# A change to a kernel

A Trainium2 kernel in raw Bass. Each change is traced through the code before it is run; then its result is given, and at the end why.

## The inputs

From the reference program:

~~~python
D_MODEL = 2048
BATCH = 1
SEQ = 512
DEPTH = 1
DEC_BATCH = 8
DEC_SEQ = 1
PAST_LEN = 256
PAGE_SIZE = 128
H_ATT = 8
DK_ATT = 64
DV_ATT = 128
H_RNN = 8
DK_RNN = 128
DV_RNN = 128
D_ATT = H_ATT * DV_ATT
D_RNN = H_RNN * DV_RNN
D_MIX = D_ATT + D_RNN
QK_ATT_W = H_ATT * 2 * DK_ATT
RNN_K_W = H_RNN * DK_RNN
IN_WIDTHS = (QK_ATT_W, QK_ATT_W, D_ATT, RNN_K_W, RNN_K_W, D_RNN, D_RNN)
D_IN = QK_ATT_W * 2 + D_ATT + RNN_K_W * 2 + D_RNN * 2
D_FF = 5632
CONV_W = 3
D_PLE = 256
ROPE_THETA = 10000.0
EPS = 1e-6
Q_BLOCK = 128
RNN_CHUNK = 16
NEG_INF = -1e30
kernel_name = "hymba_diffattn_hgrn2_convffn_step"
~~~

The reference program's inputs, by name, type and shape:

~~~text
x_prompt: float32 [1, 512, 2048]
x_sample: float32 [8, 1, 2048]
p_prompt: float32 [1, 1, 512, 256]
p_sample: float32 [1, 8, 1, 256]
cache_k: float32 [1, 20, 128, 8, 128]
cache_v: float32 [1, 20, 128, 8, 128]
state_rnn: float32 [1, 8, 8, 128, 128]
state_ffn_conv: float32 [1, 8, 2, 5632]
page_table: int32 [8, 2]
norm_mix: float32 [1, 2048]
w_in: float32 [1, 2048, 7168]
q_norm: float32 [1, 64]
k_norm: float32 [1, 64]
lam_q1: float32 [1, 64]
lam_k1: float32 [1, 64]
lam_q2: float32 [1, 64]
lam_k2: float32 [1, 64]
att_out_norm: float32 [1, 128]
rnn_out_norm: float32 [1, 128]
lower_bounds: float32 [2, 1024]
w_out: float32 [1, 2048, 2048]
norm_ffn: float32 [1, 2048]
w_gate: float32 [1, 2048, 5632]
w_up: float32 [1, 2048, 5632]
conv_w: float32 [1, 3, 5632]
conv_b: float32 [1, 5632]
w_down: float32 [1, 5632, 2048]
norm_ple: float32 [1, 2048]
w_ple_gate: float32 [1, 2048, 2048]
w_ple_proj: float32 [1, 256, 2048]
~~~

## The kernel

This version passes the check below. Parts that the changes do not touch are left out, as marked.

~~~python
from contextlib import ExitStack
import numpy as np
import concourse.bass as bass
from concourse import mybir
F32 = mybir.dt.float32
F32R = mybir.dt.float32r
I32 = mybir.dt.int32
ALU = mybir.AluOpType
ACT = mybir.ActivationFunctionType
AX = mybir.AxisListType
P = 128
D = 2048
SEQ = 512
NS = 8
T = SEQ + NS
# ... lines 16 to 19 left out
HEADS = 8
DK = 64
PAGE = 128
PAGES = 2
NPG = NS * PAGES
# ... lines 25 to 31 left out
SUB = 32
SUBS = P // SUB
# ... lines 34 to 50 left out
C_RNN = C_OUT + KT
C_FFN = C_OUT + OUT_CHUNKS
# ... lines 53 to 77 stand in the diff
    def place(self, names):
        names = list(names) + (["pad"] if len(names) % 2 else [])
# ... lines 80 to 82 left out
        self.padded = names[-1] == "pad"
    def close(self, times):
        self.base = [b + times * self.per for b in self.start]
    def last(self, it):
        return 1, it * self.per + self.start[1]
# ... lines 88 to 94 left out
    def task(self, name, it=0):
        b, i = self.at[name]
        return b, it * self.per + (self.start[b] + i + 1)
ROWS_A = {"norm_mix": 0, "norm_ffn": 16, "norm_ple": 32, "lb0": 48, "lb1": 56, "q": 64, "k": 65, "att": 66, "rnn": 67}
# ... lines 99 to 117 left out
def constants():
# ... lines 119 to 124 left out
    swap = np.zeros((P, P), np.float32)
# ... lines 126 to 144 left out
    pad = np.zeros((P, NS, NS, 2), np.float32)
# ... lines 146 to 156 left out
def program(nc, a, o):
    ctx = ExitStack()
    early, heads, late = ExitStack(), ExitStack(), ExitStack()
# ... lines 160 to 174 left out
    sq_sum = sb("sq_sum", [P, T])
    sqx = sb("sqx", [P, 2, T])
    pad_out = sb("pad_out", [32, 1])
    def K(name):
        at, w = _K[name]
        return const[:, at:at + w] if at < NKEPT else tables[:, at - NKEPT:at - NKEPT + w]
    def vec(row, n=1):
        return vecs[:, row:row + n]
# ... lines 183 to 194 left out
    score = hb("score", [P, 2, SEQ])
    wgt = hb("wgt", [P, SEQ])
    wT = hb("wT", [P, 10, P])
    k_pages = hb("k_pages", [P, NPG, P])
    k_nat = hb("k_nat", [P, 5, P])
    v_nat = hb("v_nat", [P, 5, P])
    coef = hb("coef", [16, 1])
    lb = hb("lb", [P, HEADS])
    oml = hb("oml", [P, HEADS])
    lbt = hb("lbt", [P, 3, HEADS])
    gain_a = hb("gain_a", [P, 1])
# ... lines 206 to 213 stand in the diff
    row_sum = hb("row_sum", [P, 2])
    row_inv = hb("row_inv", [P, 2])
# ... lines 216 to 220 left out
    w_sum = hb("w_sum", [P, NPG])
# ... lines 222 to 226 left out
    oT = hb("oT", [P, T])
    mix_a = hb("mix_a", [P, T])
    mix_r = hb("mix_r", [P, T])
    r_o = hb("r_o", [P, T])
    r_g = r_o
    z_f = hb("z_f", [P, T])
    z_i = hb("z_i", [P, T])
    z_r = hb("z_r", [P, T])
    z_g = hb("z_g", [P, T])
    r_k = hb("r_k", [P, T])
# ... lines 237 to 240 left out
    r_qm = hb("r_qm", [P, SEQ])
# ... lines 242 to 246 left out
    i_nat = hb("i_nat", [P, 5, P])
    ks_nat = hb("ks_nat", [NS, P])
    kh_nat = hb("kh_nat", [P, 4, P])
    intra = hb("intra", [P, 4, P])
    state = hb("state", [P, BLOCKS_T, P])
    s_state = hb("s_state", [P, NS, P])
# ... lines 253 to 290 left out
    full = [sem(f"scratch{i}_full") for i in range(2)]
    free = [sem(f"scratch{i}_free") for i in range(2)]
    S = {}
    def flag(name):
        if name not in S:
            S[name] = sem(name)
        return S[name]
    def two(ap):
        return ap.rearrange("p (a b) -> p a b", a=2)
    def flat(ap):
        return ap.rearrange("p a b -> p (a b)")
    def m_wide(b):
        return M[b][:, :, 0:TH]
# ... lines 304 to 307 left out
    scratch = Scratch()
# ... lines 309 to 318 left out
        scratch.base = [0, 0]
# ... lines 320 to 322 left out
        for plan, (h0, h1) in zip(plans, spans):
# ... lines 324 to 339 left out
    def evacuated(name, h):
        blk = BLOCKS.index(name)
        g = blk % 2
        return g_sum[g], h * PER_HEAD[g] + (blk // 2 + 1)
    def read(name, it):
        b, v = scratch.task(name, it)
        return free[b], v
    block = ctx.enter_context(nc.Block())
    @block.sync
    def _(sp):
# ... lines 350 to 362 left out
        def setup():
# ... lines 364 to 385 left out
            for n, name in enumerate(("lam_q1", "lam_k1", "lam_q2", "lam_k2")):
                sp.dma_start(lamv[:, n, :], a[name].to_broadcast([P, DK])).then_inc(flag("lam_in"), 16)
# ... lines 388 to 402 left out
        def step(plan, it, h, r, pages):
            attention = any("ssq_q" in x for x in plan)
            recurrence = any("ssq_r" in x for x in plan)
            for s in range(HALVES):
                if attention and (not isinstance(h, int) or s >= 2 * EARLY_CHUNKS):
                    weights(h, s)
                if not attention and s % 2 == 0:
                    j = s // 2
                    if j >= 2:
                        load(C_OUT + j, j % 2, w_out, 0, KC, j * P)
                    if j == 2:
                        for k in range(HEADS - 1):
# ... lines 415 to 427 stand in the diff
                if attention and s == 18:
                    b, v = scratch.task("pages1", it)
                    sp.wait_ge(full[b], v)
# ... lines 431 to 440 stand in the diff
                setup()
                for n in range(NPG):
                    pages.append(sp.value_load(pages_sb[0:1, n:n + 1], min_val=0, max_val=a["cache_k"].shape[1] - 1))
            elif what == "heads":
                plan, h0, h1 = arg
                if h0 == 0:
                    step(plan, 0, 0, None, pages)
                elif h1 == HEADS:
# ... lines 449 to 454 left out
                    sp.wait_ge(flag("mix_a_out"), (HEADS - 1) * 16)
# ... lines 456 to 468 left out
            elif what == "out":
# ... lines 470 to 474 left out
                sp.wait_ge(flag("s_state_out"), HEADS * 16)
# ... lines 476 to 502 left out
            elif what == "ple":
                with sp.Fori(0, KT // 2) as m:
                    for j in range(6):
# ... lines 506 to 508 left out
                        else:
                            n = KT - 2 * GATE_TILES
                            load(c, j % 2, w_pg, 2 * GATE_TILES, n, col)
                            sp.dma_start(w_raw[:, j % 2, n:GATE_TILES, :], w_pp[:, :, bass.ds(col, P)]).then_inc(w_landed[j % 2], 16)
# ... lines 513 to 517 left out
    def _(pe):
# ... lines 519 to 523 left out
        def task(name, it, waits=(), counts=(), reads=()):
            b, v = scratch.task(name, it)
            if not isinstance(v, int) or v >= 2:
                pe.wait_ge(free[b], v - 1)
            others = [scratch.at[x][1] for x in reads if scratch.at[x][0] != b]
            if others:
                last = [x for x in reads if scratch.at[x] == (1 - b, max(others))][0]
                pe.wait_ge(*read(last, it))
            for f, n in waits:
                pe.wait_ge(flag(f), n)
            for sem_, n in counts:
                pe.wait_ge(sem_, n)
            return b
# ... lines 537 to 540 left out
        def wide(name, it, waits, lhsT, rhs):
            wide_into(task(name, it, waits), lhsT, rhs)
# ... lines 543 to 546 left out
        def small(name, it, h, r):
            n = None if h is None else h + 1
            m = None if r is None else r + 1
# ... lines 550 to 560 stand in the diff
                for y in range(8):
                    mm = turn(M[b][:, y // 4, (y % 4) * P:(y % 4 + 1) * P], k_pages[:, i * 8 + y, :], P)
                mm.then_inc(full[b], 1)
            elif name in ("v_nat", "k_nat", "i_nat"):
                if name == "v_nat":
                    b = task(name, it, [], [evacuated("v", h)])
# ... lines 567 to 608 left out
            elif name == "s_turn":
                b = task(name, it, [], (), ["s_out"])
                turn(M[b][:, 0, 0:NS], s_o[:, :], NS).then_inc(full[b], 1)
            elif name == "att_out":
                b = task(name, it, [], (), ["w2", "w3", "v_nat"])
                for i in range(4):
                    for j in range(i + 1):
# ... lines 616 to 622 stand in the diff
                    mm = turn(M[b][:, 0, j * P:(j + 1) * P], r_kh[:, j * P:(j + 1) * P], P)
                mm.then_inc(full[b], 1)
            elif name == "intra":
                b = task(name, it, [("r_km_done", m), ("r_qm_done", m)])
                for j in range(BLOCKS_T):
                    for i in range(SUBS):
# ... lines 629 to 656 left out
        def pad(it):
            if scratch.padded:
                b = task("pad", it)
                pe.matmul(M[b][0:32, 0, 0:64], ident[:, 0:32], ident[:, 0:64], start=True, stop=True).then_inc(full[b], 1)
        def step(plan, it, h, r):
            for s in range(HALVES):
                if h is not None:
                    j = s // 2
                    c = h * HEAD_CHUNKS + j
                    blk, g = j // 2, (j // 2) % 2
                    if s % 2 == 0:
                        split_ready(c)
                    if s % 4 == 0:
                        product_free(g, h * PER_HEAD[g] + blk // 2)
                    mm = part(g, j % 2, (s % 2) * 4, (s % 4) * 4, 4, s % 4 == 0, s % 4 == 3, act2,
                              ("act_lo_ready", (s % 4) * 4 + 1) if r is None and s < 4 else None)
                    if s % 2 == 1:
                        mm.then_inc(w_used, 1)
                if h is None:
                    n = s // 2
                    if s % 2 == 0:
                        split_ready(C_OUT + n)
                        product_free(n % 2, g_out[n % 2] + n // 2)
                    mm = part(n % 2, n % 2, (s % 2) * 4, (s % 2) * 4, 4, s % 2 == 0, s % 2 == 1, act2,
                              ("act_lo_ready", KT + 1 + (s % 2) * 4) if n == 0 else None)
                    if s % 2 == 1:
                        mm.then_inc(w_used, 1)
                if r is None and s == 4:
                    sum_of_squares(SUM_EARLY)
                    pe.wait_ge(flag("tables_in"), 16)
                for name in plan[s]:
                    small(name, it, h, r)
            pad(it)
# ... lines 690 to 694 left out
        def part(g, slot, j0, k0, n, first, last, x, wait_k=None, wait_last=None):
            return passes(G[g], slot, j0, k0, n, first, last, x, wait_k, wait_last)
        def passes(out, slot, j0, k0, n, first, last, x, wait_k=None, wait_last=None):
# ... lines 698 to 726 left out
        def visit(what, arg):
# ... lines 728 to 750 left out
            elif what == "heads":
                plan, h0, h1 = arg
# ... lines 753 to 844 left out
    def _(act):
# ... lines 846 to 850 left out
        def take(name, it, waits=()):
            b, v = scratch.task(name, it)
            act.wait_ge(full[b], v)
            for f, n in waits:
                act.wait_ge(flag(f), n)
# ... lines 856 to 886 stand in the diff
                func(kT[:, i * 4:(i + 1) * 4, 0:PAST], pages_view(b), ACT.Copy).then_inc(free[b], 1)
            elif name in ("k_nat", "v_nat"):
                dst, outs = (k_nat, ("k_prompt", "k_sample")) if name == "k_nat" else (v_nat, ("v_prompt", "v_sample"))
                b = take(name, it)
                if not isinstance(h, int):
                    act.wait_ge(flag(f"{name}_out"), h * 32)
                act.activation(dst[:, 0:4, :], M[b][:, 0, :].rearrange("p (j d) -> p j d", j=4), ACT.Copy)
                act.activation(dst[0:NS, 4, :], M[b][0:NS, 1, 0:P], ACT.Copy).then_inc(free[b], 1)
                act.wait_ge(free[b], scratch.task(name, it)[1])
                pr = o[outs[0]][0, 0].rearrange("g t h d -> t g h d")[:, :, bass.ds(h, 1), :].rearrange("t g h d -> t g (h d)")
                act.dma_start(pr, dst[:, 0:4, :]).then_inc(flag(f"{name}_out"), 16)
                sa = o[outs[1]][0, :, 0, bass.ds(h, 1), :].rearrange("b h d -> b (h d)")
                act.dma_start(sa, dst[0:NS, 4, :]).then_inc(flag(f"{name}_out"), 16)
# ... lines 900 to 907 left out
            elif name.startswith("late_score"):
# ... lines 909 to 911 left out
                func(score[:, 1, 0:w], score[:, 1, 0:w], ACT.Copy, scale=row_lam[:, 0:1]).then_inc(flag("second_done"), 1)
# ... lines 913 to 923 left out
            elif name == "s_turn":
                b = take(name, it)
                func(oT[:, SEQ:T], M[b][:, 0, 0:NS], ACT.Copy).then_inc(free[b], 1)
            elif name == "att_out":
                b = take(name, it)
                func(oT[:, 0:SEQ], M[b][:, 0, :], ACT.Copy).then_inc(free[b], 1)
# ... lines 930 to 936 stand in the diff
                func(i_nat[0:NS, 4, :], M[b][0:NS, 1, 0:P], ACT.Copy)
                func(ks_nat[:, :], M[b][0:NS, 1, P:2 * P], ACT.Copy).then_inc(free[b], 1)
            elif name == "kh_nat":
                b = take(name, it)
                func(kh_nat[:, :, :], M[b][:, 0, :].rearrange("p (j d) -> p j d", j=4), ACT.Copy).then_inc(free[b], 1)
            elif name == "rnn":
                b = take(name, it)
                func(r_o[:, 0:SEQ], M[b][:, 0, :], ACT.Copy).then_inc(free[b], 1)
            elif name == "s_rnn":
                b = take(name, it)
                func(r_o[:, SEQ:T], M[b][:, 0, 0:NS], ACT.Copy).then_inc(free[b], 1)
# ... lines 948 to 954 stand in the diff
            act.dma_start(mix_d[bass.ds(row, 1), :, :].rearrange("k p t -> p (k t)"), tile[:, :]).then_inc(flag(f"{name}_out"), 16)
        def mixed(k, src):
            func(act_hi[:, k, :], src, ACT.Copy).then_inc(flag("act_hi_ready"), 1)
        def mixed_back(k):
            act.wait_ge(flag(f"mix_in{k}"), 16)
            mixed(k, xT[:, k, :])
        def step(plan, it, h, r):
            for s in range(HALVES):
# ... lines 963 to 965 left out
                        mixed_back(k)
# ... lines 967 to 1001 stand in the diff
                if h is not None and s == 4:
                    act.wait_ge(*evacuated("q", h))
# ... lines 1004 to 1030 stand in the diff
        def squares(n, slot, src):
            if not isinstance(n, int) or n >= 2:
                act.wait_ge(flag("sq_sum_done"), n - 1)
            func(sqx[:, slot, :], src, ACT.Square).then_inc(flag("squares"), 1)
        def norm(b, v):
            act.wait_ge(full[b], v)
            func(two(R[:, :]), m_wide(b), ACT.Ln, scale=1.0 / D, bias=K("eps")).then_inc(free[b], 1)
            act.wait_ge(free[b], v)
            func(R[:, :], R[:, :], ACT.Exp, scale=-0.5).then_inc(flag("R_ready"), 1)
        def write_x(t0, t1, *tasks):
            for name in tasks:
                act.wait_ge(*read(name, 0))
            act.dma_start(xt_d.rearrange("k p t -> p k t")[:, :, t0:t1], xT0[:, :, t0:t1]).then_inc(flag("xT_written"), 16)
        norm_task = None
        def visit(what, arg):
            nonlocal norm_task
            if what == "early":
# ... lines 1048 to 1055 left out
                act.wait_ge(*read("rows_a", 0))
                act.wait_ge(*read("rows_b", 0))
# ... lines 1058 to 1074 left out
            elif what == "heads":
                plan, h0, h1 = arg
# ... lines 1077 to 1150 left out
            elif what == "ple":
# ... lines 1152 to 1165 left out
                def ple(m, x, before, last=False):
# ... lines 1167 to 1175 left out
                    func(gate[:, :], gate[:, :], ACT.Sigmoid).then_inc(flag("gate_done"), 1)
# ... lines 1177 to 1187 left out
    def _(dve):
# ... lines 1189 to 1192 left out
        def take(name, it, waits=()):
            b, v = scratch.task(name, it)
            dve.wait_ge(full[b], v)
            for f, n in waits:
                dve.wait_ge(flag(f), n)
            return b
        def scaled(g, z, n):
# ... lines 1200 to 1203 left out
            dve.tensor_tensor(z[:, 0:TA], z[:, 0:TA], low_part[:, :], ALU.add).then_inc(g_sum[g], 1)
        def added(g, x, n):
            dve.tensor_tensor(x, high_sums(G[g]), x, ALU.add).then_inc(g_low[g], 1)
            dve.wait_ge(g_low[g], n)
            dve.tensor_tensor(x[:, 0:TA], low_sums(G[g]), x[:, 0:TA], ALU.add).then_inc(g_free[g], 1)
        def evacuate(name, h, z):
            blk = BLOCKS.index(name)
            dve.wait_ge(w_used, h * HEAD_CHUNKS + 2 * blk + 2)
            scaled(blk % 2, z[:, :], h * PER_HEAD[blk % 2] + (blk // 2 + 1))
# ... lines 1213 to 1222 stand in the diff
                z, dst, i, sig = (z_q, q_rot, 1, "q_rot_done") if name == "rot_q" else (z_k, k_rot, 2, "k_rot_done")
                b = take(name, it)
                dve.tensor_tensor(two(rot[:, :]), m_wide(b), two(K("sin")), ALU.mult).then_inc(free[b], 1)
                dve.wait_ge(free[b], scratch.task(name, it)[1])
                dve.wait_ge(flag("cos_done"), h * 2 + i)
                dve.tensor_tensor(dst[:, :], z[:, :], rot[:, :], ALU.add).then_inc(flag(sig), 1)
                dve.wait_ge(flag(sig), n)
                if name == "rot_q":
                    dve.tensor_tensor(q_pad[:, :, :], q_rot[:, SEQ:T].unsqueeze(2).broadcast_to([P, NS, 16]),
                                      K("pad_q").rearrange("p (b c) -> p b c", b=NS), ALU.mult).then_inc(flag("q_pad_done"), 1)
                else:
                    dve.tensor_copy(kT[:, :, PAST:PAST + 1].rearrange("p b o -> p (b o)"), k_rot[:, SEQ:T]).then_inc(flag("kT_new_done"), 1)
            elif name == "v_nat":
                dve.wait_ge(*evacuated("v", h))
# ... lines 1237 to 1266 left out
            elif name == "s_score":
# ... lines 1268 to 1271 left out
                dve.wait_ge(*read(name, it))
# ... lines 1273 to 1278 left out
                dve.tensor_scalar(new_w[0:16, :], K("pairs")[0:16, :], s_p[:, PAST:PAST + 1], None, ALU.mult).then_inc(flag("new_w_done"), 1)
            elif name == "s_prob":
                b = take(name, it)
                dve.tensor_reduce(w_sum[:, :], M[b][:, 0, 0:32].rearrange("p (x w) -> p x w", w=2), AX.X, ALU.add).then_inc(flag("w_sum_done"), 1)
                dve.tensor_copy(new_v[0:16, :], M[b][0:16, 1, 0:P]).then_inc(free[b], 1)
                dve.wait_ge(flag("w_sum_done"), n)
                wp = w_pad[:, :, :].rearrange("p (b g) c -> p b g c", g=PAGES)
                for g in range(PAGES):
# ... lines 1287 to 1295 stand in the diff
                dve.wait_ge(free[b], scratch.task(name, it)[1])
                dve.tensor_tensor(intra[:, :, :], intra[:, :, :],
                                  K("pairs_in").unsqueeze(1).broadcast_to([P, BLOCKS_T, P]), ALU.mult).then_inc(flag("intra_done"), 1)
            elif name == "upd":
                b = take(name, it, [("exp_b", m)])
# ... lines 1301 to 1311 left out
                dve.wait_ge(*read("i_nat", it))
                dve.tensor_tensor(s_iexp[:, :, :], i_nat[0:NS, 4:5, :].broadcast_to([NS, NS, P]),
                                  K("delta_p")[0:NS, :].unsqueeze(2).broadcast_to([NS, NS, P]), ALU.mult).then_inc(flag("s_iexp_done"), 1)
            elif name == "s_upd":
                b = take(name, it, [("f_s_done", m), ("s_state_in", r * 16 + 16)])
                for y in range(NS):
# ... lines 1318 to 1327 stand in the diff
            for s in range(HALVES):
                if h is not None and s % 4 == 0 and s > 0:
                    name = BLOCKS[s // 4 - 1]
                    evacuate(name, h, {"q": z_q, "k": z_k, "v": z_v, "f": z_f, "i": z_i, "r": z_r}[name])
                if r is not None and s == 0:
                    evacuate("g", r, z_g)
                if h is None and s % 2 == 0 and s > 0:
                    out_sum(s // 2 - 1)
                if h is None and s == 0:
                    for k in range(4):
                        mixed(k, xT[:, k, :])
# ... lines 1339 to 1372 stand in the diff
                                      rs[:, :, MID:MID + 1].broadcast_to([P, SEQ // SUB, SUB]), ALU.subtract).then_inc(flag("b_mid"), 1)
                    for i in range(SUBS):
                        w, mid = (i + 1) * SUB, i * SUB + MID
# ... lines 1376 to 1383 stand in the diff
        def mixed(k, src):
            dve.wait_ge(flag("act_hi_ready"), KT + k + 1)
            dve.tensor_tensor(act_lo[:, k, :], src, act_hi[:, k, :].bitcast(F32), ALU.subtract).then_inc(flag("act_lo_ready"), 1)
        def out_sum(n):
            dve.wait_ge(w_used, C_OUT + n + 1)
            dve.wait_ge(flag(f"x_back{n}"), 16)
            added(n % 2, xT[:, n, :], g_out[n % 2] + (n // 2 + 1))
        def operand(k, src, gain, n):
            dve.wait_ge(flag("act_hi_ready"), n)
            dve.scalar_tensor_tensor(act_lo[:, k, :], src, gain, act_hi[:, k, :].bitcast(F32), ALU.mult, ALU.subtract).then_inc(flag("act_lo_ready"), 1)
        def add_squares(n, slot):
# ... lines 1395 to 1397 left out
            dve.tensor_tensor(sq_sum[:, :], sq_sum[:, :], sqx[:, slot, :], ALU.add).then_inc(flag("sq_sum_done"), 1)
        def zero_sum(n):
            dve.memset(sq_sum[:, :], 0.0).then_inc(flag("sum_zeroed"), 1)
            dve.wait_ge(flag("sum_zeroed"), n)
        def pad(it):
            if scratch.padded:
                b = take("pad", it)
                dve.tensor_copy(pad_out[:, :], M[b][0:32, 0, 0:1]).then_inc(free[b], 1)
        def visit(what, arg):
            if what == "early":
# ... lines 1408 to 1411 left out
                dve.wait_ge(*read("rows_a", 0))
                dve.wait_ge(*read("rows_b", 0))
# ... lines 1414 to 1418 left out
                dve.wait_ge(*read("x31", 0))
# ... lines 1420 to 1456 left out
            elif what == "heads":
                plan, h0, h1 = arg
# ... lines 1459 to 1540 left out
            elif what == "ple":
                def ple(m, x, first=False, last=False):
# ... lines 1543 to 1559 left out
                    dve.tensor_tensor(gate[:, 0:TA], gate[:, 0:TA], low_part[:, :], ALU.add).then_inc(flag("pp_done"), 1)
# ... lines 1561 to 1564 left out
                    dve.tensor_tensor(y_t[:, x, :], column(xT, n), gate[:, :], ALU.add).then_inc(flag("y_done"), 1)
# ... lines 1566 to 1571 left out
                ple(KT // 2 - 1, 1, last=True)
        phases(visit)
# ... lines 1574 to 1594 stand in the diff
                for name in ("xs", "x31", "x30"):
                    pool.wait_ge(*read(name, 0))
                for i in range(POOL_TILES):
                    x = xT0[:, SUM_EARLY + i, :]
                    dst = sq_sum if i == 0 else sq_pool
                    if i > 0:
                        pool.wait_ge(flag("pool_sum"), 2 * i - 1)
                    nc.gpsimd.tensor_tensor(dst[:, :], x, x, ALU.mult).then_inc(flag("pool_sum"), 1)
                    if i > 0:
                        pool.wait_ge(flag("pool_sum"), 2 * i)
                        nc.gpsimd.tensor_tensor(sq_sum[:, :], sq_sum[:, :], sq_pool[:, :], ALU.add).then_inc(flag("pool_sum"), 1)
# ... lines 1606 to 1609 left out
                nc.gpsimd.memset(new_w[:, :], 0.0).then_inc(flag("zeros_set"), 1)
                nc.gpsimd.memset(new_v[:, :], 0.0).then_inc(flag("zeros_set"), 1)
# ... lines 1612 to 1623 stand in the diff
        "norm_mix", "w_in", "q_norm", "k_norm", "lam_q1", "lam_k1", "lam_q2", "lam_k2", "att_out_norm", "rnn_out_norm",
        "lower_bounds", "w_out", "norm_ffn", "w_gate", "w_up", "conv_w", "conv_b", "w_down", "norm_ple", "w_ple_gate",
# ... lines 1626 to 1652 left out
~~~

## The check

Each version is built for the chip and then run in the instruction-level simulator with its race detector on. The run must end, and the outputs must be finite and agree with the reference within bounds. A version can fail by a data race, a semaphore race, a deadlock, NaN or inf, wrong values, a read of memory that it has not written, or a refusal by the build. The simulator fills memory that was never written with NaN and refuses most reads of bytes that still belong to an earlier tile.

## Change 1, to the kernel above

~~~diff
--- before.py
+++ after.py
@@ -53,25 +53,27 @@
 C_PLE = C_FFN + GROUPS * GROUP_CHUNKS
 C_END = C_PLE + PLE_CHUNKS
 ATTENTION = {
-    6: ["ssq_q"], 8: ["rot_q"], 10: ["ssq_k"],
-    12: ["rot_k"], 13: ["pages0"], 14: ["pages1", "v_nat"], 15: ["k_nat", "score0"],
-    16: ["s_score"], 17: ["score1"], 18: ["w0"], 19: ["s_prob", "score2", "w1"],
-    21: ["score3"], 22: ["w2"], 24: ["w3", "s_out"], 25: ["s_turn", "att_out"], 27: ["ssq_a"],
+    10: ["ssq_q", "ssq_k"], 12: ["pages0"], 13: ["pages1", "rot_q"], 14: ["rot_k"], 15: ["v_nat", "k_nat"],
+    16: ["score0", "s_score"], 17: ["score1"], 18: ["w0"], 19: ["s_prob", "score2", "w1"],
+    21: ["score3"], 22: ["w2"], 24: ["w3", "s_out"], 25: ["s_turn"], 27: ["att_out"],
 }
 RECURRENCE = {
-    3: ["i_nat"], 7: ["kh_nat"], 9: ["upd"], 11: ["intra"], 14: ["rnn"], 16: ["s_upd"], 18: ["s_rnn"], 20: ["ssq_r"],
+    0: ["i_nat"], 1: ["kh_nat"], 2: ["upd"], 3: ["intra"], 5: ["rnn"], 7: ["s_upd"], 8: ["s_rnn"], 11: ["ssq_r", "ssq_a"],
+}
+RECURRENCE_ALONE = {
+    0: ["ssq_a", "i_nat", "kh_nat", "upd", "intra"], 3: ["rnn"], 5: ["s_upd"], 7: ["s_rnn"], 10: ["ssq_r"],
 }
 HALVES = 2 * HEAD_CHUNKS
-K_PAGES_AT = {True: {10: range(NPG)}, False: {6: range(0, 6), 8: range(6, 11), 10: range(11, NPG)}}
+K_PAGES_AT = {True: {10: range(NPG)}, False: {4: range(0, 6), 6: range(6, 11), 8: range(11, NPG)}}
 V_PAGES_AT = {18: range(0, 6), 20: range(6, 11), 22: range(11, NPG)}
 def tasks_of(attention, recurrence):
     plan = []
+    of_recurrence = RECURRENCE if attention else RECURRENCE_ALONE
     for s in range(HALVES):
-        plan.append((RECURRENCE.get(s, []) if recurrence else []) + (ATTENTION.get(s, []) if attention else []))
+        plan.append((of_recurrence.get(s, []) if recurrence else []) + (ATTENTION.get(s, []) if attention else []))
     return plan
 def late_parts(plan, s):
-    late = ["late_" + name for name in plan[s - 1] if name.startswith("score")] if s > 0 else []
-    return (["late_ssq_r"] if s > 1 and "ssq_r" in plan[s - 2] else []) + late
+    return ["late_" + name for name in plan[s - 1] if name.startswith("score")] if s > 0 else []
 class Scratch:
     def __init__(self):
         self.base = [0, 0]
@@ -206,8 +208,10 @@
     z_q = hb("z_q", [P, T])
     z_k = hb("z_k", [P, T])
     z_v = hb("z_v", [P, T])
-    sq, rot, zn = sqx[:, 0, :], sqx[:, 1, :], sq_sum
+    sq, rot = sqx[:, 0, :], sqx[:, 1, :]
+    sq_k = rot
     rr = hb("rr", [P, T])
+    zn_q, zn_k = rr, sq
     q_rot, k_rot = z_q, z_k
     row_max = hb("row_max", [P, 2])
     neg_max = hb("neg_max", [P, 2])
@@ -415,13 +419,14 @@
                             x_back(k)
                     if 4 <= j < 4 + HEADS - 1:
                         x_back(HEADS + j - 4)
-                if attention and s == (10 if r is None else 6):
+                if s == (10 if r is None else 4):
                     if r is None:
                         sp.wait_ge(flag("xT_written"), 16)
                         sp.wait_ge(flag("act_lo_ready"), KT)
                         sp.wait_ge(flag("sq_sum_done"), SUM_EARLY)
                     else:
-                        sp.wait_ge(flag("mix_a_done"), h)
+                        sp.wait_ge(flag("sq_a"), h)
+                        sp.dma_start(s_state[:, :, :], a["state_rnn"][0, :, bass.ds(r, 1), :, :].rearrange("b h k v -> k (b h) v")).then_inc(flag("s_state_in"), 16)
                 if attention and s in K_PAGES_AT[r is None]:
                     for n in K_PAGES_AT[r is None][s]:
                         sp.dma_start(k_pages[:, n, :], a["cache_k"][0, bass.ds(pages[n], 1), :, bass.ds(h, 1), :].rearrange("g t h d -> (g t) (h d)")).then_inc(flag("k_pages_in"), 16)
@@ -431,10 +436,6 @@
                 if attention and s in V_PAGES_AT:
                     for n in V_PAGES_AT[s]:
                         sp.dma_start(v_pages[:, n, :], a["cache_v"][0, bass.ds(pages[n], 1), :, bass.ds(h, 1), :].rearrange("g t h d -> (g t) (h d)")).then_inc(flag("v_pages_in"), 16)
-                if recurrence and s == 8:
-                    if not attention:
-                        sp.wait_ge(flag("mix_a_done"), HEADS)
-                    sp.dma_start(s_state[:, :, :], a["state_rnn"][0, :, bass.ds(r, 1), :, :].rearrange("b h k v -> k (b h) v")).then_inc(flag("s_state_in"), 16)
         pages = []
         def visit(what, arg):
             if what == "early":
@@ -550,11 +551,11 @@
             if name == "ssq_q":
                 wide(name, it, [("sq_q", n)], K("ones64"), sq)
             elif name == "rot_q":
-                wide(name, it, [("zn_done", h * 2 + 1)], K("swap"), zn)
+                wide(name, it, [("zn_done", h * 2 + 1)], K("swap"), zn_q)
             elif name == "ssq_k":
-                wide(name, it, [("sq_k", n)], K("ones64"), sq)
+                wide(name, it, [("sq_k", n)], K("ones64"), sq_k)
             elif name == "rot_k":
-                wide(name, it, [("zn_done", h * 2 + 2)], K("swap"), zn)
+                wide(name, it, [("zn_done", h * 2 + 2)], K("swap"), zn_k)
             elif name in ("pages0", "pages1"):
                 i = int(name[-1])
                 b = task(name, it, [("k_pages_in", h * (NPG * 16) + NPG * 16)])
@@ -616,7 +617,7 @@
                         mm = pe.matmul(M[b][:, 0, i * P:(i + 1) * P], v_nat[:, j, :], wT[:, i * (i + 1) // 2 + j, :], start=j == 0, stop=j == i)
                 mm.then_inc(full[b], 1)
             elif name == "ssq_a":
-                wide(name, it, [("sq_a", n)], K("ones"), sq)
+                wide(name, it, [("sq_a", m)], K("ones"), mix_a)
             elif name == "kh_nat":
                 b = task(name, it, [("r_kh_done", m)])
                 for j in range(4):
@@ -856,31 +857,24 @@
             return b
         def func(out, in_, f, **kw):
             return act.activation(out, in_, f, **kw)
+        SUMS = {"ssq_q": (rr, DK, "rr_q"), "ssq_k": (sq, DK, "rr_k"), "ssq_a": (mix_a, P, "rr_a"), "ssq_r": (mix_r, P, "rr_r")}
+        def log_sum(name, it):
+            dst, count, _ = SUMS[name]
+            b = take(name, it)
+            func(two(dst[:, :]), m_wide(b), ACT.Ln, scale=1.0 / count, bias=K("eps")).then_inc(free[b], 1)
+        def inv_root(name, it):
+            dst, _, sig = SUMS[name]
+            act.wait_ge(*read(name, it))
+            func(dst[:, :], dst[:, :], ACT.Exp, scale=-0.5).then_inc(flag(sig), 1)
         def small(name, it, h, r):
             n = None if h is None else h + 1
             m = None if r is None else r + 1
-            if name in ("ssq_q", "ssq_k", "ssq_a", "ssq_r"):
-                if name == "ssq_a":
-                    b, v = scratch.last(it)
-                    act.wait_ge(full[b], v)
-                else:
-                    b, v = take(name, it), scratch.task(name, it)[1]
-                count = DK if name in ("ssq_q", "ssq_k") else P
-                if name == "ssq_k":
-                    act.wait_ge(flag("zn_done"), h * 2 + 1)
-                elif name == "ssq_r":
-                    if h is not None:
-                        act.wait_ge(flag("zn_done"), h * 2 + 2)
-                elif name == "ssq_a":
-                    act.wait_ge(*evacuated("r", h))
-                elif name == "ssq_q":
-                    if h is not None and not isinstance(h, int):
-                        act.wait_ge(flag("mix_a_done"), h)
-                ln = func(two(rr[:, :]), m_wide(b), ACT.Ln, scale=1.0 / count, bias=K("eps"))
-                ln.then_inc(free[b], 1)
-                act.wait_ge(free[b], v)
-                sig = {"ssq_q": "rr_q", "ssq_k": "rr_k", "ssq_a": "rr_a", "ssq_r": "rr_r"}[name]
-                func(rr[:, :], rr[:, :], ACT.Exp, scale=-0.5).then_inc(flag(sig), 1)
+            if name in ("ssq_q", "ssq_k"):
+                log_sum(name, it)
+            elif name in ("ssq_a", "ssq_r"):
+                if h is None:
+                    log_sum(name, it)
+                    inv_root(name, it)
             elif name in ("pages0", "pages1"):
                 i = int(name[-1])
                 b = take(name, it)
@@ -930,7 +924,9 @@
                 act.wait_ge(free[b], scratch.task(name, it)[1])
                 sb_, sv = scratch.task("s_turn", it)
                 act.wait_ge(free[sb_], sv)
-                func(sq[:, :], oT[:, :], ACT.Square).then_inc(flag("sq_a"), 1)
+                if r is not None:
+                    act.wait_ge(flag("mix_a_out"), r * 16 + 16)
+                func(mix_a[:, :], oT[:, :], ACT.Square).then_inc(flag("sq_a"), 1)
             elif name == "i_nat":
                 b = take(name, it)
                 func(i_nat[:, 0:4, :], M[b][:, 0, :].rearrange("p (j d) -> p j d", j=4), ACT.Copy).then_inc(flag("i_nat_done"), 1)
@@ -948,7 +944,6 @@
                 act.wait_ge(free[b], scratch.task(name, it)[1])
                 b3, v3 = scratch.task("rnn", it)
                 act.wait_ge(free[b3], v3)
-                act.wait_ge(flag("s_state_out"), r * 16 + 16)
                 func(mix_r[:, :], r_o[:, :], ACT.Square).then_inc(flag("sq_r"), 1)
         def write_mix(name, h, tile, row):
             act.wait_ge(flag(f"{name}_done"), h + 1)
@@ -967,35 +962,34 @@
                 if s % 2 == 0 and (r is not None or s >= 2 * EARLY_CHUNKS - 2):
                     j = s // 2 + 1
                     split((HEADS if h is None else h) * HEAD_CHUNKS + j, (HEADS if h is None else h) * len(BLOCKS) + j // 2, j % 2)
-                if r is not None and s == 0:
-                    small("ssq_a", it, r, None)
                 for name in late_parts(plan, s):
                     small(name, it, h, r)
                 if h is None and s == 0:
                     for k in range(4, HEADS - 1):
                         mixed_back(k)
-                    act.wait_ge(flag("mix_a_done"), HEADS)
-                    mixed(HEADS - 1, mix_a[:, :])
                 if h is None and s % 2 == 0 and 2 <= s < 2 * HEADS:
                     mixed_back(HEADS + s // 2 - 1)
                 if h is None and s == 24:
                     act.wait_ge(flag("mix_r_done"), HEADS)
                     mixed(KT - 1, mix_r[:, :])
-                if r is not None and s == 0:
-                    act.wait_ge(*evacuated("f", r))
+                if h is not None and s == 17:
+                    act.wait_ge(*evacuated("f", h))
                     func(r_k[:, :], z_f[:, :], ACT.Sigmoid, scale=-1.0)
                     func(z_f[:, :], z_f[:, :], ACT.Sigmoid).then_inc(flag("sig_f"), 1)
+                if r is not None and s == (17 if h is not None else 12):
+                    act.wait_ge(flag("r_normed"), r + 1)
                     act.wait_ge(*evacuated("g", r))
-                    func(r_g[:, :], z_g[:, :], ACT.Sigmoid).then_inc(flag("sig_g"), 1)
-                    act.wait_ge(flag("f_done"), r + 1)
+                    func(mix_r[:, :], z_g[:, :], ACT.Sigmoid).then_inc(flag("sig_g"), 1)
+                if h is not None and s == 17:
+                    act.wait_ge(flag("f_done"), h + 1)
                     func(r_kh[:, :], z_f[:, 0:SEQ], ACT.Ln).then_inc(flag("log_f"), 1)
-                if r is not None and s == 2:
-                    act.wait_ge(flag("b_left"), r + 1)
+                if h is not None and s == 18:
+                    act.wait_ge(flag("b_left"), h + 1)
                     func(r_kh[:, :], r_kh[:, :], ACT.Exp).then_inc(flag("exp_left"), 1)
-                    act.wait_ge(flag("b_mid"), r + 1)
+                    act.wait_ge(flag("b_mid"), h + 1)
                     func(r_qm[:, :], r_qm[:, :], ACT.Exp).then_inc(flag("exp_mid"), 1)
-                if r is not None and s == 4:
-                    act.wait_ge(flag("mid_b"), r * SUBS + SUBS)
+                if h is not None and s == 20:
+                    act.wait_ge(flag("mid_b"), h * SUBS + SUBS)
                     for i in range(SUBS):
                         func(r_km(i), r_km(i), ACT.Exp).then_inc(flag("exp_km"), 1)
                     func(r_e[:, :], r_b[:, :], ACT.Exp).then_inc(flag("exp_b"), 1)
@@ -1004,27 +998,36 @@
                     func(sq[:, :], z_q[:, :], ACT.Square).then_inc(flag("sq_q"), 1)
                 if h is not None and s == 8:
                     act.wait_ge(*evacuated("k", h))
-                    func(sq[:, :], z_k[:, :], ACT.Square).then_inc(flag("sq_k"), 1)
-                if h is not None and s == 10:
+                    func(sq_k[:, :], z_k[:, :], ACT.Square).then_inc(flag("sq_k"), 1)
+                if h is not None and s == 12:
+                    beside = ["ssq_r", "ssq_a"] if r is not None else []
+                    for name in beside:
+                        log_sum(name, it)
+                    for name in ["ssq_q", "ssq_k"] + beside:
+                        inv_root(name, it)
+                if h is not None and s == 14:
                     act.wait_ge(flag("q_rot_done"), h + 1)
                     for m_ in range(2):
                         e = func(q_map[:, m_, :], q_rot[:, 0:SEQ], ACT.Copy, scale=K("maps")[:, m_:m_ + 1])
                     e.then_inc(flag("q_map_done"), 1)
                 for name in plan[s]:
-                    if name != "ssq_a":
-                        small(name, it, h, r)
-                if r is not None and s == 13:
+                    small(name, it, h, r)
+                if h is None and s == 0:
+                    act.wait_ge(flag("mix_a_done"), HEADS)
+                    mixed(HEADS - 1, mix_a[:, :])
+                if r is not None and s == 4:
                     act.wait_ge(*read("upd", it))
                     act.dma_start(o["rnn_prompt"][0, 0, bass.ds(r, 1), :, :].rearrange("h k v -> k (h v)"), state[:, BLOCKS_T - 1, :]).then_inc(flag("state_out"), 16)
-                if r is not None and s == 17:
+                if r is not None and s == 9:
                     act.wait_ge(*read("s_upd", it))
                     act.dma_start(o["rnn_sample"][0, :, bass.ds(r, 1), :, :].rearrange("b h k v -> k (b h) v"), s_state[:, :, :]).then_inc(flag("s_state_out"), 16)
                 if r is not None and s == 23 and h is not None:
                     write_mix("mix_r", r, mix_r, r + HEADS)
-                if r is not None and s == 3 and h is not None:
+                if r is not None and s == 14 and h is not None:
                     write_mix("mix_a", r, mix_a, r)
+                if r is not None and s == 20:
+                    act.wait_ge(flag("s_state_out"), r * 16 + 16)
             if r is not None and h is not None:
-                act.wait_ge(flag("mix_a_out"), r * 16 + 16)
                 act.wait_ge(flag("mix_r_out"), r * 16 + 16)
         def operand(k, src, gain):
             func(act_hi[:, k, :], src, ACT.Copy, scale=gain).then_inc(flag("act_hi_ready"), 1)
@@ -1213,10 +1216,10 @@
         def small(name, it, h, r):
             n = None if h is None else h + 1
             m = None if r is None else r + 1
-            if name in ("ssq_q", "ssq_k"):
-                z, gain, i = (z_q, ROWS_A["q"], 1) if name == "ssq_q" else (z_k, ROWS_A["k"], 2)
+            if name in ("norm_q", "norm_k"):
+                z, zn, gain, i = (z_q, zn_q, ROWS_A["q"], 1) if name == "norm_q" else (z_k, zn_k, ROWS_A["k"], 2)
                 dve.wait_ge(flag("rr_q" if i == 1 else "rr_k"), n)
-                dve.scalar_tensor_tensor(zn[:, :], z[:, :], vec(gain), rr[:, :], ALU.mult, ALU.mult).then_inc(flag("zn_done"), 1)
+                dve.scalar_tensor_tensor(zn[:, :], z[:, :], vec(gain), zn[:, :], ALU.mult, ALU.mult).then_inc(flag("zn_done"), 1)
                 dve.wait_ge(flag("zn_done"), h * 2 + i)
                 dve.tensor_tensor(z[:, :], zn[:, :], K("cos"), ALU.mult).then_inc(flag("cos_done"), 1)
             elif name in ("rot_q", "rot_k"):
@@ -1287,9 +1290,9 @@
                     t = dve.tensor_tensor(wp[:, :, g, :], w_sum[:, g * NS:(g + 1) * NS].unsqueeze(2).broadcast_to([P, NS, NS]),
                                           K("delta8").rearrange("p (b c) -> p b c", b=NS), ALU.mult)
                 t.then_inc(flag("w_pad_done"), 1)
-            elif name == "ssq_a":
-                dve.wait_ge(flag("rr_a"), n)
-                dve.scalar_tensor_tensor(mix_a[:, :], oT[:, :], gain_a[:, 0:1], rr[:, :], ALU.mult, ALU.mult).then_inc(flag("mix_a_done"), 1)
+            elif name == "norm_a":
+                dve.wait_ge(flag("rr_a"), m)
+                dve.scalar_tensor_tensor(mix_a[:, :], oT[:, :], gain_a[:, 0:1], mix_a[:, :], ALU.mult, ALU.mult).then_inc(flag("mix_a_done"), 1)
             elif name == "intra":
                 b = take(name, it)
                 dve.tensor_scalar(flat(intra[:, :, :]), M[b][:, 0, :], FINITE, -FINITE, ALU.min, ALU.max).then_inc(free[b], 1)
@@ -1318,10 +1321,12 @@
                     t = dve.scalar_tensor_tensor(s_state[:, y, :], s_state[:, y, :], f_s[:, y:y + 1],
                                                  M[b][:, y // 4, (y % 4) * P:(y % 4 + 1) * P], ALU.mult, ALU.add)
                 t.then_inc(free[b], 1)
-            elif name == "late_ssq_r":
+            elif name == "norm_r":
                 dve.wait_ge(flag("rr_r"), m)
-                dve.scalar_tensor_tensor(r_o[:, :], r_o[:, :], vec(ROWS_A["rnn"]), rr[:, :], ALU.mult, ALU.mult).then_inc(flag("r_normed"), 1)
-                dve.wait_ge(flag("r_normed"), m)
+                dve.scalar_tensor_tensor(r_o[:, :], r_o[:, :], vec(ROWS_A["rnn"]), mix_r[:, :], ALU.mult, ALU.mult).then_inc(flag("r_normed"), 1)
+            elif name == "gate_r":
+                dve.wait_ge(flag("sig_g"), m)
+                dve.tensor_tensor(z_g[:, :], z_g[:, :], mix_r[:, :], ALU.mult).then_inc(flag("r_gate"), 1)
                 dve.wait_ge(flag("r_gate"), m)
                 dve.tensor_tensor(mix_r[:, :], r_o[:, :], z_g[:, :], ALU.mult).then_inc(flag("mix_r_done"), 1)
         def step(plan, it, h, r):
@@ -1339,34 +1344,31 @@
                 if s % 2 == 0 and (r is not None or s >= 2 * EARLY_CHUNKS - 2):
                     j = s // 2 + 1
                     low((HEADS if h is None else h) * HEAD_CHUNKS + j, j % 2)
-                if r is not None and s == 0:
-                    small("ssq_a", it, r, None)
                 for name in late_parts(plan, s):
                     small(name, it, h, r)
                 if h is None and s == 0:
                     for k in range(4, HEADS - 1):
                         mixed(k, xT[:, k, :])
+                    small("norm_a", it, h, r)
                     mixed(HEADS - 1, mix_a[:, :])
                 if h is None and s % 2 == 0 and 2 <= s < 2 * HEADS:
                     k = HEADS + s // 2 - 1
                     mixed(k, xT[:, k, :])
                 if h is None and s == 24:
                     mixed(KT - 1, mix_r[:, :])
-                if r is not None and s == 0:
-                    dve.wait_ge(flag("sig_f"), r + 1)
-                    dve.tensor_scalar(z_f[:, :], z_f[:, :], oml[:, bass.ds(r, 1)], lb[:, bass.ds(r, 1)], ALU.mult, ALU.add).then_inc(flag("f_done"), 1)
-                    dve.wait_ge(flag("f_done"), r + 1)
+                if h is not None and s == 17:
+                    dve.wait_ge(flag("sig_f"), h + 1)
+                    dve.tensor_scalar(z_f[:, :], z_f[:, :], oml[:, bass.ds(h, 1)], lb[:, bass.ds(h, 1)], ALU.mult, ALU.add).then_inc(flag("f_done"), 1)
+                    dve.wait_ge(flag("f_done"), h + 1)
                     dve.tensor_copy(f_s[:, :], z_f[:, SEQ:T]).then_inc(flag("f_s_done"), 1)
-                    dve.tensor_scalar(r_k[:, :], r_k[:, :], oml[:, bass.ds(r, 1)], None, ALU.mult).then_inc(flag("r_k_done"), 1)
-                    dve.wait_ge(flag("sig_g"), r + 1)
-                    dve.tensor_tensor(z_g[:, :], z_g[:, :], r_g[:, :], ALU.mult).then_inc(flag("r_gate"), 1)
-                    dve.wait_ge(flag("log_f"), r + 1)
+                    dve.tensor_scalar(r_k[:, :], r_k[:, :], oml[:, bass.ds(h, 1)], None, ALU.mult).then_inc(flag("r_k_done"), 1)
+                    dve.wait_ge(flag("log_f"), h + 1)
                     dve.tensor_tensor_scan(r_b[:, :], K("restart"), r_kh[:, :], 0.0, ALU.mult, ALU.add).then_inc(flag("scan_done"), 1)
-                    dve.wait_ge(flag("scan_done"), r + 1)
+                    dve.wait_ge(flag("scan_done"), h + 1)
                     rb = r_b[:, :].rearrange("p (c t) -> p c t", t=P)
                     dve.tensor_tensor(r_kh[:, :].rearrange("p (c t) -> p c t", t=P),
                                       rb[:, :, P - 1:P].broadcast_to([P, BLOCKS_T, P]), rb, ALU.subtract).then_inc(flag("b_left"), 1)
-                if r is not None and s == 2:
+                if h is not None and s == 18:
                     rb = r_b[:, :].rearrange("p (c t) -> p c t", t=P)
                     rs = r_b[:, :].rearrange("p (c t) -> p c t", t=SUB)
                     dve.tensor_tensor(r_qm[:, :].rearrange("p (c t) -> p c t", t=SUB), rs,
@@ -1376,8 +1378,16 @@
                         dve.tensor_tensor(r_km(i), rb[:, :, mid:mid + 1].broadcast_to([P, BLOCKS_T, w]), rb[:, :, 0:w],
                                           ALU.subtract).then_inc(flag("mid_b"), 1)
                 for name in plan[s]:
-                    if name != "ssq_a":
-                        small(name, it, h, r)
+                    small(name, it, h, r)
+                if h is not None and s == 12:
+                    small("norm_q", it, h, r)
+                    small("norm_k", it, h, r)
+                if r is not None and s == (12 if h is not None else 10):
+                    small("norm_r", it, h, r)
+                if r is not None and h is not None and s == 12:
+                    small("norm_a", it, h, r)
+                if r is not None and s == (18 if h is not None else 12):
+                    small("gate_r", it, h, r)
             if r is not None and h is not None:
                 dve.wait_ge(flag("state_out"), r * 16 + 16)
                 dve.wait_ge(flag("mix_r_out"), r * 16 + 16)
@@ -1574,21 +1584,22 @@
     @block.gpsimd
     def _(pool):
         def step(plan, it, h, r):
-            if r is None:
+            if h is None:
                 return
-            pool.wait_ge(flag("exp_left"), r + 1)
-            pool.wait_ge(flag("r_k_done"), r + 1)
+            pool.wait_ge(flag("exp_left"), h + 1)
+            pool.wait_ge(flag("r_k_done"), h + 1)
             nc.gpsimd.tensor_tensor(r_kh[:, :], r_k[:, 0:SEQ], r_kh[:, :], ALU.mult).then_inc(flag("r_kh_done"), 1)
-            pool.wait_ge(flag("exp_mid"), r + 1)
-            nc.gpsimd.tensor_tensor(r_qm[:, :], z_r[:, 0:SEQ], r_qm[:, :], ALU.mult).then_inc(flag("r_qm_done"), 1)
             rk = r_k[:, 0:SEQ].rearrange("p (c t) -> p c t", t=P)
             for i in range(SUBS):
                 w = (i + 1) * SUB
-                pool.wait_ge(flag("exp_km"), r * SUBS + (i + 1))
+                pool.wait_ge(flag("exp_km"), h * SUBS + (i + 1))
                 t = nc.gpsimd.tensor_tensor(r_km(i), r_km(i), rk[:, :, 0:w], ALU.mult)
             t.then_inc(flag("r_km_done"), 1)
-            pool.wait_ge(flag("exp_b"), r + 1)
-            pool.wait_ge(flag("r_qm_done"), r + 1)
+            pool.wait_ge(flag("exp_mid"), h + 1)
+            pool.wait_ge(flag("exp_b"), h + 1)
+            pool.wait_ge(*evacuated("r", h))
+            nc.gpsimd.tensor_tensor(r_qm[:, :], z_r[:, 0:SEQ], r_qm[:, :], ALU.mult).then_inc(flag("r_qm_done"), 1)
+            pool.wait_ge(flag("r_qm_done"), h + 1)
             nc.gpsimd.tensor_tensor(r_qd, z_r[:, 0:SEQ], r_e[:, :], ALU.mult).then_inc(flag("r_qd_done"), 1)
         def visit(what, arg):
             if what == "early":
@@ -1612,12 +1623,10 @@
             elif what == "heads":
                 plan, h0, h1 = arg
                 if h0 == 0:
-                    return
-                if h1 == HEADS:
+                    step(plan, 0, 0, None)
+                elif h1 == HEADS:
                     with pool.Fori(h0, h1) as h:
                         step(plan, h - 1, h, h - 1)
-                else:
-                    step(plan, 0, None, HEADS - 1)
         phases(visit)
     ctx.close()
 _INS = ["x_prompt", "x_sample", "p_prompt", "p_sample", "cache_k", "cache_v", "state_rnn", "state_ffn_conv", "page_table",
~~~

### Trace

1. Hunks in order.
 - The plan tables are reordered. `ssq_a` moves from ATTENTION to the recurrence, with RECURRENCE_ALONE for the last step.
 - `sq_k = rot`, `zn_q = rr` and `zn_k = sq` replace `zn = sq_sum`.
 - SP loads `k_pages` and `s_state` at s=4, after `sq_a`.
 - PE `ssq_a` reads `mix_a`.
 - ACT splits each norm into `log_sum` and `inv_root`. It squares into `mix_a`, puts the sigmoid of `z_g` in `mix_r`, and runs the f chain on h at s=17, 18 and 20.
 - DVE gets norm_q, norm_k, norm_a, norm_r and gate_r, and the f chain moves to h.
 - Pool runs on h, with r_km before r_qm.

2. Task counts. Attention had 22 names and has 21. The recurrence had 8 and has 9. The first step was 22 and is now 21 plus pad. The middle is 30 both ways. The last was 8 and is now 9 plus pad. The pad path is therefore newly live. PE calls `pad(it)` at the end of its step. DVE defines `pad`, but its printed step ends at the `mix_r_out` wait with no call, so any call lies in the omitted heads visit. The printed definitions match: PE increments `full[b]`, and DVE takes it and increments `free[b]`. The caller is unseen and cannot carry the verdict.

3. q and k norm, step h=0. ACT writes `sq` at s=4 and `sq_k` (sqx slot 1) at s=8. Could slot 1 still be read by an early `add_squares`? `evacuated("k")` implies a product scaled by R, and R follows the sum matmul, so the early reads have ended. At s=10 PE runs ssq_q, then ssq_k. ACT's Ln for ssq_k overwrites `sq`, which ssq_q streamed. It waits for ssq_k's `full`, and the Trainium skill's TensorE page says matmuls complete in program order, so ssq_q has ended too.

4. At s=12 ACT runs `inv_root`, which waits `read(name, it)`, the Ln's own completion. DVE waits `rr_q`, then writes `zn[:, :]` in place over `rr`. It waits `zn_done` at 2h+1 before the cosine product. norm_k does the same in `sq` with 2h+2. PE's rot_q (s=13) and rot_k (s=14) wait those values. rot_q writes `rot`, which is `sq_k`. Its reader ssq_k ended before `rr_k`, for which DVE waited in norm_k. Before rot_k reuses `rot`, DVE has waited `q_rot_done`. For h=1, ACT's write of `sq` at s=4 follows the scores of head 0, which need `k_rot`. The rewrite of `rr` follows `q_rot_done`.

5. Middle step, h=1, r=0, banks. PE issues ssq_q and ssq_k at s=10, then ssq_r and ssq_a at s=11. The second pair needs the banks of the first freed. ACT's `small` at s=10 issues both Ln operations without waiting on DVE. At s=12 it issues the two Ln for r and a before `pages0`. No circular wait forms.

6. `mix_a` life. Head 0 squares into it at s=27 with `sq_a` = 1. In the next step ssq_a waits m=1, Ln and Exp rewrite it, and norm_a waits `rr_a` ≥ 1 and multiplies by `oT`. `write_mix` at s=14 waits `mix_a_done`. Head 1's square waits `mix_a_out` ≥ 16, which is r*16+16. The s_turn write of `oT` at s=25 comes after the ACT wait on `mix_a_done` at s=14, so norm_a's read is over.

7. `mix_r` life. It is squared at s=8, read by PE at s=11, and rewritten by Ln and Exp at s=12. norm_r reads it. ACT at s=17 waits `r_normed` before the sigmoid overwrites it. gate_r waits `sig_g`, then `r_gate`, then overwrites `mix_r`. `write_mix` follows at s=23, and the step-end wait is `mix_r_out` ≥ r*16+16. `r_o` is rewritten at the next s=5, after ACT waited `mix_r_done`.

8. The removed `s_state_out` wait is replaced at s=20. SP's next `s_state` load waits `sq_a` ≥ h, an increment at s=27 of the previous step, after that s=20 wait. With r=1, h=2, `sq_a` ≥ 2 means `s_state_out` ≥ 16. The load cannot overtake the store. The `k_pages` reload is also behind `sq_a`, while pages1 ran at s=13.

9. f chain, h=0. DVE evacuates f at s=16. At s=17 ACT gives `sig_f`, DVE gives `f_done`, ACT gives `log_f`, and DVE scans and gives `b_left`. DVE's gate_r no longer stands between them. At s=18 DVE gives `b_mid` and `mid_b`, up to h*4+4. At s=20 ACT waits that and gives `exp_km` and `exp_b`. Pool waits `evacuated("r", 0)`, filled by DVE at s=24, before reading `z_r`. No other engine in step 0 waits for Pool's results, and PE waits r_kh_done at the next s=1 with m=1.

10. Are the r buffers overwritten for h while r still uses them? The readers i_nat (s=0), kh_nat (1), upd (2), intra (3), rnn (5), s_upd (7) and s_rnn (8) are all taken by ACT or DVE by s=8. The rewrite starts at s=17, and `rr_r` ties ACT's results to DVE. `f_s` is read and rewritten by DVE, and its read in s_upd is complete through ACT's wait on `s_upd` at s=9, before the `rr_r` for which DVE waits at s=12. `r_e` is rewritten at s=20 after `mid_b`, later than DVE's upd. The storage behind `r_km`, `r_qd` and `r_e` is not printed, so an alias with attention data cannot be judged.

11. Does `lb`/`oml` exist at h=0, s=17, where it is now first read? The fill is in omitted lines, and likewise the wait for `K("restart")`.

12. Last step, r=7. PE's first half needs low parts 0 to 3, and its second half needs 4 to 7. Part 7 needs norm_a, thus ssq_a, which is in plan[0], between those halves. ACT runs ssq_a, i_nat and kh_nat, then waits `mix_a_done` ≥ 8. DVE reaches norm_a before `mixed(7)` and before upd. PE's kh_nat needs only ACT and Pool. The order closes. norm_r at s=10 precedes the s=12 sigmoid, and gate_r follows.

13. SP in the last step executes `sp.wait_ge(flag("sq_a"), h)`. The old branch named HEADS there. Whether SP passes HEADS or None lies in the omitted lines. With 8 the wait is correct, and None would not build.

14. Weighing. No printed line gives a race, a cycle or a wrong count. The riskiest new access is the early `s_state` load, closed by `sq_a` ≥ h behind `act.wait_ge(flag("s_state_out"), r * 16 + 16)`. The remainder is SP's h, the pad caller, the `lb` fill and hidden aliases. The forecast is a pass.

Verdict before the run: it passes the check (chance of passing: 72 in 100).

### Result

The version deadlocked.

~~~text
DeadlockException: Deadlock detected!
simulate(): machine quiescent with 7 timeline(s) still parked — deadlock:
  Core 0: ACT waits for PE, PE waits for ACT.
  The program has branches, so an instruction said to be still to come may never run.
  Core 0: ACT is stuck at I-5057 (Activation, kernel.py:859): scratch1_full (Sem112) is 17 and must be >= 18. PE I-1891 (Matmult, kernel.py:541) would add 1, but comes 4 instructions after I-1887, where PE is stuck; 28 more instructions would add to it.
  Core 0: PE is stuck at I-1887 (EventSemaphore, just before kernel.py:541): scratch1_free (Sem114) is 16 and must be >= 17. ACT I-5057 (Activation, kernel.py:859) would add 1, but ACT is stuck at it; 29 more instructions would add to it.
  Core 0: DVE is stuck at I-6378 (TensorTensor, kernel.py:1194): w_hi_ready (Sem102) is 16 and must be >= 17. ACT I-5045 (Activation, kernel.py:851) adds 1 on each pass of its loop, and ACT is stuck in that loop at I-5057; 62 more instructions would add to it.
  Core 0: PL is stuck at I-7537 (EventSemaphore, just before kernel.py:1591): exp_left (Sem218) is 1 and must be >= 2. ACT I-5259 (Activation, kernel.py:859) would add 1, but comes 90 instructions after I-5057, where ACT is stuck.
  Core 0: SP is stuck at I-472 (EventSemaphore, just before kernel.py:366): w_hi_ready (Sem102) is 16 and must be >= 17. ACT I-5045 (Activation, kernel.py:851) adds 1 on each pass of its loop, and ACT is stuck in that loop at I-5057; 62 more instructions would add to it.
~~~

## Trying a fix

Step 2 saw the uncalled DVE `pad` but dismissed it. `pad` is likely scratch1 task 17: `scratch1_full` is 17, `scratch1_free` 16. PE's next task, `kh_nat`, needs free 17 at I-1887; ACT's I-5057 needs full 18. DVE's step must call `pad(it)`, matching PE's.

~~~diff
--- before.py
+++ after.py
@@ -1389,4 +1389,5 @@
                 if r is not None and s == (18 if h is not None else 12):
                     small("gate_r", it, h, r)
+            pad(it)
             if r is not None and h is not None:
                 dve.wait_ge(flag("state_out"), r * 16 + 16)
~~~

DVE now drains the pad of the 21-name first step and of the 9-name last step, so each filled buffer is freed once; the even middle step emits nothing. PE's pad needs nothing later from DVE, so no cycle forms. A left-out call after the last step would free twice, and the later steps have not run yet, so a hidden race remains possible. A pass is the likelier outcome. Chance of passing: 77 in 100.

The patched version passed the check.

The run confirms that the pad lacked its consumer and that no left-out second call upsets the counts, a possibility the forecast raised by guess. It was not run on a chip. The patch cures the fault, adds no order to the middle step and gives up no part of the change. One wording is off: "PE's next task, `kh_nat`" is the next on bank 1, since `i_nat` comes first, on the other bank.

## Why change 1 failed

The rule is in the code's own counts: every scratch task needs one increment of `full[b]` and one of `free[b]`, since PE waits `free[b]` for `v - 1`. Before the change the steps had 22, 30 and 8 names, all even, so `scratch.padded` was false and the missing call was harmless. A chip would hang too, since the hang guide in the Trainium skill lists an unsatisfiable semaphore wait as a cause.

The trace in hindsight. The forecast was wrong at step 2. It counted 21 and 9, said the pad path was newly live and saw that the DVE `step` ends without a call. It then supposed that "any call lies in the omitted heads visit". Nothing printed supported that, and its claim that the unseen caller "cannot carry the verdict" was false: the missing call alone decided the run.

PE calls `pad(it)` inside its own `step`, after the loop. The printed end of DVE's `step` goes from `dve.wait_ge(flag("mix_r_out"), r * 16 + 16)` straight to `def mixed`. The old even counts mean that this path had not run for the heads steps, so the passing kernel vouched for no caller there.

Step 14's claim of no cycle or wrong count is therefore false, and step 5's "No circular wait forms" holds only for the norm tasks that it follows: the first bank-1 task of the middle step already cannot start. Step 13's doubt about SP's `h` and step 11's about `lb` are settled for the simulator, since the patched version passes with both unchanged.

To carry over. When a plan change alters the number of tasks shared between two banks, recount the parity of each step; if a padding task becomes live for the first time, find the call of both its producer and its consumer before passing it.
